# A change to a kernel

A Trainium2 kernel in raw Bass. Each change is traced through the code before it is run; then its result is given, and at the end why.

## The inputs

From the reference program:

~~~python
D_MODEL = 1024
BATCH = 1
SEQ = 256
DEPTH = 4
CHUNK = 64
N_MIXERS = 3
HEAD_DIM = 64
N_HEADS = D_MODEL // HEAD_DIM
D_FF = -(-8 * D_MODEL // (3 * 256)) * 256
RMS_EPS = 1e-6
ROPE_THETA = 10000.0
RW_DECAY_LORA = max(32, int(round(1.8 * D_MODEL ** 0.5 / 32)) * 32)
RW_AAA_LORA = max(32, int(round(1.8 * D_MODEL ** 0.5 / 32)) * 32)
RW_MV_LORA = max(32, int(round(1.3 * D_MODEL ** 0.5 / 32)) * 32)
RW_GATE_LORA = max(32, int(round(0.6 * D_MODEL ** 0.8 / 32)) * 32)
RW_GN_EPS = HEAD_DIM * 1e-5
SB_QBLOCK = 128
DS_TOPK_MAX = 256
DS_IDX_HEADS = 8
DS_IDX_DIM = 64
DS_QBLOCK = CHUNK
DS_IN_WIDTH = 3 * D_MODEL + DS_IDX_HEADS * DS_IDX_DIM + DS_IDX_DIM + DS_IDX_HEADS
N_RWKV = (DEPTH + 2) // 3
N_SB = (DEPTH + 1) // 3
N_DSA = DEPTH // 3
DEPTH_2 = 2
GRID_W = 64
CTX_LEN = 256
EPS = 1e-6
N_MOD = 9
D_FF_2 = 2816
CONV_A_W = 256
CONV_A_K = 3
SGU_W = 256
SGU_GROUPS = 4
SGU_GROUP_W = SGU_W // SGU_GROUPS
CHUNK_2 = 128
DA_HEADS = 4
DA_HEAD_DIM = 64
CONF_W = 256
def setup_inputs(seed=0):
    out = dict(first_inputs(seed))
    for name, value in second_inputs(seed + 1).items():
        if name != "x":
            out[name + "_2"] = value
    return out
def setup_inputs(seed=0):
    import zlib
    import numpy as np
    out = dict(_drawn_inputs(seed))
    spreads = {}
    factors = {'norm_mix': 3.098,
     'norm_ffn': 3.861,
     'rw_w1': 8.0,
     'rw_w2': 8.0,
     'rw_a0': 3.478,
     'rw_v0': 8.0,
     'rw_v1': 3.573,
     'rw_v2': 3.525,
     'rw_k_k': 5.325,
     'rw_k_a': 3.224,
     'rw_ln_w': 7.197,
     'rw_ln_b': 7.513,
     'ds_q_norm': 8.0,
     'ds_k_norm': 8.0,
     'norm_g_2': 4.588,
     'sgu_b_2': 56.1,
     'lam_p_2': 3.077,
     'subln_g_2': 200.0,
     'conf_db_2': 64.0,
     'conf_ln_g_2': 200.0,
     'conf_ln_b_2': 200.0,
     'final_g_2': 23.686}
    for name, (base, spread) in spreads.items():
        noise = np.random.default_rng([zlib.crc32(name.encode()), seed]).standard_normal(out[name].shape)
        drawn = base * np.exp(spread * noise) if base else spread * noise
        out[name] = jnp.asarray(drawn.astype(out[name].dtype))
    for name, factor in factors.items():
        out[name] = (out[name] * factor).astype(out[name].dtype)
    return out
~~~

## The kernel

This version passes the check below. Parts that the changes do not touch are left out, as marked.

~~~python
from contextlib import ExitStack, contextmanager
import numpy as np
import concourse.bass as bass
import concourse.mybir as mybir
F32 = mybir.dt.float32
F32R = mybir.dt.float32r
ACT = mybir.ActivationFunctionType
ALU = mybir.AluOpType
AX_X = mybir.AxisListType.X
P = 128
S = 256
TT = S // P
D = 1024
C = D // P
H = 16
DH = 64
# ... lines 17 to 19 left out
CHUNK = 64
NCH = S // CHUNK
L_W, L_A, L_G, L_V = 64, 64, 160, 32
# ... lines 23 to 30 left out
RING = 4
# ... lines 32 to 57 left out
    def after(self, eng, sem, n=1):
        have = self.at(eng, sem) + n
        self.start(eng, sem, have)
        if (sem, name_of(eng)) in self.turns:
            i, per = self.turns[sem, name_of(eng)]
            assert have > 0
            return i * per + have
        return have if have > 0 else None
# ... lines 66 to 93 left out
    return Projection(name, C, [(w, 0, 0, 1, 0, operand)], by_chunk=True)
def pair(name, w_a, col_a, kc_a, w_b, col_b, kc_b, n_out, operand_a, operand_b):
    return Projection(name, n_out // P, [(w_a, col_a, 0, kc_a, 0, operand_a), (w_b, col_b, 0, kc_b, 1, operand_b)])
def constants():
# ... lines 98 to 100 left out
    parts = {}
# ... lines 102 to 119 left out
    inv = (1.0 / (np.float32(10000.0) ** (np.arange(half, dtype=np.float32) / np.float32(half)))).astype(np.float32)
    ang = (np.arange(S, dtype=np.float32)[None, :] * inv[np.arange(P) % half][:, None]).astype(np.float32)
    parts["cos_head"], parts["sin_head"] = np.cos(ang), np.sin(ang)
    inv = (np.float32(10000.0) ** (-np.arange(nf, dtype=np.float32) / np.float32(nf))).astype(np.float32)
    grid = np.stack([np.arange(S) // 64, np.arange(S) % 64]).astype(np.float32)
    d = np.arange(P) % DA_D
    ang = (grid[d // (2 * nf)] * inv[d % nf][:, None]).astype(np.float32)
    parts["cos_axial"], parts["sin_axial"] = np.cos(ang), np.sin(ang)
# ... lines 128 to 141 stand in the diff
        a = np.asarray(a, np.float32)
        at[name] = (n, a.shape[1])
        cols.append(a)
        n += a.shape[1]
    return np.ascontiguousarray(np.concatenate(cols, axis=1)), at
def vector_rows():
    rows, at, n = [], {}, 0
# ... lines 149 to 151 left out
        at[name] = n
# ... lines 153 to 156 left out
    rows, at, n = [], {}, 0
    for name, k in (("conv_a_w_2", CA_K * D2), ("conf_dw_2", CF_K * D2), ("conf_db_2", D2),
                    ("conf_ln_g_2", D2), ("conf_ln_b_2", D2)):
        at[name] = n
# ... lines 161 to 163 left out
def build(nc, a, out, CONST_AT):
# ... lines 165 to 168 left out
    ADA_GROUPS = N_MOD * D // ADA_N
    ADA_FIRST = ADA_GROUPS - 4 * NCH
    ADA_SETS = 3
    with ExitStack() as ctx:
        place = [-(-nc.sbuf_base // 64) * 64]
        def sb(name, cols, dt=F32, at=None):
            off = place[0] if at is None else at
            t = nc.alloc_sbuf_tensor_at(name, [P, cols], dt, offset=off)
            if at is None:
                place[0] += -(-cols * 4 // 64) * 64
            return t
# ... lines 180 to 190 left out
        CTX = sb("CTX", C * S)
# ... lines 192 to 200 left out
        eps = sb("eps", 3)
        STD = sb("STD", S)
        RSTD = sb("RSTD", S)
        silu = [sb(f"silu{i}", S) for i in range(2)]
        hid = sb("hid", S)
        place[0] += (64 - place[0]) % 256
        w_at = []
        W = []
        for i in range(9):
            w_at.append(place[0])
            W.append(sb(f"W{i}", C * S))
        HH = sb("HH", FC * S, F32R, at=w_at[0])
        HL = sb("HL", FC * S, F32R, at=w_at[0] + FC * S * 4)
        OUTH = sb("OUTH", C * S, F32R, at=w_at[7])
        OUTL = sb("OUTL", C * S, F32R, at=w_at[8])
        SQSUM, SQLAST = (sb(f"sq{k}", S, at=w_at[5] + (C // 2 + k) * S * 4) for k in range(2))
        VF = sb("VF", C * S)
        l_at = place[0]
# ... lines 219 to 224 left out
        bank = [ctx.enter_context(nc.psum_tensor(f"bank{i}", [P, 512], F32)) for i in range(8)]
        def const(name):
            o, n = CONST_AT[name]
            return cst[:, o:o + n]
# ... lines 229 to 234 left out
        after, repeat = counts.after, counts.repeat
# ... lines 236 to 277 left out
        dve_step = sem("dve_step")
# ... lines 279 to 295 left out
        scan_in = sem("scan_in")
        gram_ready = sem("gram_ready")
        turned_ready = sem("turned_ready")
        turned_taken = sem("turned_taken")
        gram_taken = sem("gram_taken")
# ... lines 301 to 307 left out
        sol_taken = sem("sol_taken")
        chunk_out = sem("chunk_out")
        state_ready = sem("state_ready")
        y_taken = sem("y_taken")
        side_done = sem("side_done")
# ... lines 313 to 444 left out
        def steps_of(eng, g, per, step, peel=False, last_straight=False):
            full = g.steps // g.body
            first = 1 if peel or any(counts.at(eng, x) < 0 for x in per) else 0
            last = full - (1 if last_straight else 0)
# ... lines 449 to 474 left out
        def sp_direct(sp, name):
# ... lines 476 to 478 left out
            before = sum(x.n_panels for x in order[:order.index(g)] if not x.direct)
            for rnd in range(ADA_GROUPS):
                if rnd == 1:
                    sp.wait_ge(panels_done, before)
# ... lines 483 to 492 left out
        def sp_panels(sp, name):
# ... lines 494 to 496 left out
            def step(s, j):
                for k in range(g.pps):
                    slot = (g.p0 + j * g.pps + k) % RING
                    if behind_direct and isinstance(s, int) and s * g.pps + k < RING:
                        last = int(order[at - 1].name[3:]) * ADA_GROUPS * RING + RING * (ADA_GROUPS - ADA_SETS)
                        sp.wait_ge(direct_used, last + s * g.pps + k + 1)
# ... lines 503 to 518 left out
        def act_round(act, g, q):
            slot, n = (g.p0 + q) % RING, g.panels[q % g.pps][3] * g.width
            act.wait_ge(raw_landed[slot], after(act, raw_landed[slot], 16))
            act.activation(whi[slot][:, 0:n], raw[slot][:, 0:n], ACT.Copy).then_inc(hi_ready, 1)
        def act_panels(act, name, work=None, by_hand=False, then=None):
# ... lines 524 to 561 left out
        def act_prepare(act, host, s):
# ... lines 563 to 575 left out
            if (host, s) in ROOT_AT:
                act.wait_ge(sums_ready, after(act, sums_ready))
                act.activation(STD[:, :], bank[4][:, 0:S], ACT.Sqrt, bias=eps[:, 0:1], scale=1.0 / D).then_inc(std_ready, 1)
# ... lines 579 to 620 left out
        def act_high_parts(act, name, until):
            f = FFN[name]
            for c in range(high_made[0], until):
# ... lines 624 to 635 left out
                act.activation(AH_v[:, c, 0:S], xc, ACT.Copy, scale=f.gain(c)).then_inc(hi_part, 1)
# ... lines 637 to 757 left out
        def take_copy(dve, dst, scale=None):
            def take(s, j, banks):
                o = dst[:, bass.ds(s * S, S)]
                if scale is None:
                    dve.tensor_copy(o, banks[0][:, 0:S]).then_inc(bank_free, 1)
                else:
                    dve.tensor_scalar(o, banks[0][:, 0:S], scale, None, ALU.mult).then_inc(bank_free, 1)
            return take
        def take_tokens(dve, dst):
            def take(s, j, banks):
                for tt in range(TT):
                    dve.tensor_copy(dst[:, tt, bass.ds(s * S, S)], banks[tt][:, 0:S]).then_inc(bank_free, 1)
            return take
        def take_residual(dve, x, gate=None):
            def take(s, j, banks):
                o = x[:, bass.ds(s * S, S)]
                if gate is None:
                    dve.tensor_tensor(o, o, banks[0][:, 0:S], ALU.add).then_inc(bank_free, 1)
# ... lines 776 to 787 left out
        def act_norm(act, x, h=None, shift=None):
# ... lines 789 to 791 left out
            act.activation(STD[:, :], bank[4][:, 0:S], ACT.Sqrt, bias=eps[:, 0:1], scale=1.0 / D).then_inc(std_ready, 1)
            if h is None:
                return
            for c in range(C):
# ... lines 796 to 799 left out
                else:
                    act.activation(o, i, ACT.Copy).then_inc(hi_part, 1)
# ... lines 802 to 848 left out
        def act_ffn(act, name):
# ... lines 850 to 864 left out
            def gate(s, j, k):
                if k == 0 and isinstance(s, int) and s == 0:
                    act.wait_ge(sums_ready, after(act, sums_ready))
                    act.activation(STD[:, :], bank[4][:, 0:S], ACT.Sqrt, bias=eps[:, 0:1], scale=1.0 / D).then_inc(std_ready, 1)
# ... lines 869 to 888 left out
        def dve_ffn_explicit(dve, name):
            hidden = bank[5][:, 0:S]
            def take(s, j, banks):
                dve.wait_ge(silu_ready, after(dve, silu_ready))
                o = bass.ds(s * S, S)
                dve.tensor_tensor(hidden, silu[j % 2][:, :], banks[1][:, 0:S], ALU.mult).then_inc(bank_free, 2)
# ... lines 895 to 901 left out
        def dve_ffn(dve, name):
# ... lines 903 to 914 left out
            def step(s, j):
                banks = [bank[(g.t0 + j * g.tiles + t) % RING] for t in range(g.tiles)]
# ... lines 917 to 920 left out
                dve.tensor_tensor(bank[6][:, b * S:(b + 1) * S], banks[0][:, 0:S], RSTD[:, :], ALU.mult).then_inc(gate_ready, 1)
# ... lines 922 to 924 left out
                dve.tensor_tensor(up, banks[1][:, 0:S], RSTD[:, :], ALU.mult).then_inc(bank_free, 2)
# ... lines 926 to 954 left out
        def act_inverse_root(act, t):
            act.activation(t, t, ACT.Ln).then_inc(act_step, 1)
            act.wait_ge(act_step, after(act, act_step))
            act.activation(t, t, ACT.Exp, scale=-0.5).then_inc(root_ready, 1)
        offset = sb("offset", 4)
        log_probe = sb("log_probe", 1)
# ... lines 961 to 977 stand in the diff
        ADA_VISITS = (0, 3, 6, 9, 12, 15, 18, 20)
        CENTRE = sb("CENTRE", P, at=a_at)
        CENTRED, SPREAD = bank[0:4], bank[4:8]
        FIRST_TILES = 3
        cond = sb("cond", C * 32)
# ... lines 983 to 986 left out
        def lora_parts(layer):
            parts = [("w", RW_XB, lw1, L_W), ("a", RW_XB, la1, L_A)]
# ... lines 989 to 1024 left out
        def pe_lora_out(pe, part, act_known=False):
            name = part[0]
            banks = lora_banks(name)
# ... lines 1028 to 1059 left out
        def act_lora_out(act, part, j):
            name = part[0]
            dst = {"w": RW_CUM, "a": RW_A, "v": RW_XA, "g": RW_G}[name]
            banks = lora_banks(name)
# ... lines 1064 to 1078 left out
        def act_entry(act, layer):
            if layer:
# ... lines 1081 to 1083 left out
                act.activation(STD[:, :], bank[4][:, 0:S], ACT.Sqrt, bias=eps[:, 0:1], scale=1.0 / D).then_inc(std_ready, 1)
            tile = act_panels(act, f"rw{layer}.r", by_hand=True)
            def high(c):
                act.wait_ge(mixed_ready, after(act, mixed_ready))
                act.activation(AH_v[:, c, 0:S], rw_mixed(c), ACT.Copy).then_inc(hi_part, 1)
            for c in range(C):
# ... lines 1090 to 1092 left out
                act.activation(RW_H[:, c * S:(c + 1) * S], rw_h(c), ACT.Copy).then_inc(h_copied, 1)
# ... lines 1094 to 1153 left out
        def dve_take_r(dve, layer):
            dve.wait_ge(panels_done, after(dve, panels_done, C))
            for b in range(RING):
                dve.tensor_copy(RW_R[:, b * 2 * S:(b + 1) * 2 * S], bank[b][:, :]).then_inc(bank_free, 2)
            dve.wait_ge(bank_free, tiles_of(f"rw{layer}.r"))
        def act_rwkv(act, layer):
            j = layer // 3
            parts = lora_parts(layer)
# ... lines 1162 to 1170 left out
            act.wait_ge(lora_in, after(act, lora_in, len(parts)))
            for c in range(C):
                cs, scale = slice(c * S, (c + 1) * S), vec("rw_k_k", j, c)
# ... lines 1174 to 1180 left out
            act.wait_ge(lora_taken, after(act, lora_taken, 8 * len(parts)) - 8)
# ... lines 1182 to 1190 left out
            act.activation(RW_XB[:, :], RW_CUM[:, :], ACT.Exp, scale=DECAY).then_inc(exp_ready, 1)
            act.wait_ge(exp_ready, after(act, exp_ready))
            act.activation(RW_CUM[:, :], RW_CUM[:, :], ACT.Exp, scale=-DECAY).then_inc(exp_ready, 1)
            act.wait_ge(exp_ready, after(act, exp_ready))
            for s in range(4, C):
                tile(s)
            act_ada_rows(act, bank[0], ADA_FIRST)
# ... lines 1198 to 1207 stand in the diff
                    for h, banks in zip(HALF, INV_BANKS):
                        act.wait_ge(inv_half, after(act, inv_half))
                        o, i = IT[:, h], banks[0][:, h]
                        if lv == 5:
                            o, i = blocks(o, lv, 1), blocks(i, lv, 1)
                        act.activation(o, i, ACT.Copy).then_inc(inv_half_taken, 1)
                    if ch == 1 and lv < 5:
                        if lv == 1:
                            act.wait_ge(bonus_gated, after(act, bonus_gated))
                        for c in (2 * lv - 2, 2 * lv - 1):
                            cs = slice(c * S, (c + 1) * S)
                            op = act.activation(RW_G[:, cs], RW_G[:, cs], ACT.Copy, scale=vec("rw_ln_w", layer // 3, c))
                        if lv == 4:
                            op.then_inc(gate_scaled, 1)
# ... lines 1222 to 1228 stand in the diff
                                   OUT_BANKS[k][:, h].rearrange("p (c t) -> p c t", t=CHUNK),
                                   ACT.Copy).then_inc(y_taken if ch < NCH - 1 else head_in, 1)
                act_ada_place(act, layer // 3, ADA_BANK, ADA_FIRST + 4 * ch, 4)
            out_panels = G[f"rw{layer}.out"]
            pairs = [slice(2 * p * S, 2 * (p + 1) * S) for p in range(4)]
            def squared_pair(p):
                act.wait_ge(centred, after(act, centred))
                act.activation(RW_B[:, pairs[p]], CENTRED[p][:, :], ACT.Square).then_inc(centre_squares, 1)
# ... lines 1237 to 1246 left out
            for p in range(4):
                act.wait_ge(spread_ready, after(act, spread_ready))
                act.activation(SPREAD[p][:, :], SPREAD[p][:, :], ACT.Ln, bias=eps[:, 2:3], scale=1.0 / DH).then_inc(act_step, 1)
            for p in range(4):
                act.wait_ge(act_step, after(act, act_step))
                act.activation(SPREAD[p][:, :], SPREAD[p][:, :], ACT.Exp, scale=-0.5).then_inc(root_ready, 1)
            for p in range(4):
                act.wait_ge(y_gated, after(act, y_gated))
                act.activation(OUTH[:, pairs[p]], SPREAD[p][:, :], ACT.Copy).then_inc(hi_part, 1)
# ... lines 1256 to 1275 left out
        def act_ada_rows(act, ps, groups):
            act.wait_ge(direct_used, after(act, direct_used, RING * groups))
            act.activation(ada_tok[0:32 * groups, :], ps[0:32 * groups, :], ACT.Copy).then_inc(ada_rows, 1)
# ... lines 1279 to 1295 left out
        def pe_scan(pe, layer):
            V = rw_values(layer)
            halves = [[(c, slice(DH * hh, DH * hh + DH)) for c in range(C // 2 * h, C // 2 * (h + 1)) for hh in range(2)]
                      for h in range(2)]
            heads = halves[0] + halves[1]
            visits = [0]
            SIDES = (slice(0, DH), slice(DH, 2 * DH))
            def other(r):
                return SIDES[1 - r.start // DH]
            def fill():
                ch, v = visits[0] // VISITS, visits[0] % VISITS
# ... lines 1307 to 1314 left out
            pe.wait_ge(scan_in, after(pe, scan_in))
            pe.wait_ge(ada_ready, after(pe, ada_ready))
            for ch in range(NCH):
                def tok(t, c, r):
                    return t[r, c * S + ch * CHUNK:c * S + (ch + 1) * CHUNK]
                def sq(t, c, r):
                    return t[r, c * DH:(c + 1) * DH]
                last = ch == NCH - 1
                def straight(o, stat, mov, c):
                    for r in SIDES:
                        mm = pe.matmul(sq(o, c, r), stat(c, r), mov(c, r), start=True, stop=True)
                    return mm
                def crossed(o, stat, mov, c):
                    for r, x in zip(SIDES, SIDES[::-1]):
                        mm = pe.matmul(sq(o, c, x), stat(c, r), mov(c, r), start=True, stop=True)
                    return mm
                def of(t):
# ... lines 1332 to 1355 stand in the diff
                    mm.then_inc(side_done, 1)
# ... lines 1357 to 1381 stand in the diff
                                o, y = blocks(o, lv, 1), blocks(y, lv, 1)
                            mm = pe.matmul(o, sq(LOFF, c, r), y, start=True, stop=True)
                        mm.then_inc(inv_half, 1)
# ... lines 1385 to 1391 stand in the diff
                                           start=True, stop=True)
                            if lv < 5:
                                mm = pe.matmul(blocks(sq(INV_BANKS[h][2], c, r), lv, 0), sq(IT, c, r), blocks(sq(IX, c, r), lv, 0),
                                               start=True, stop=True)
                        mm.then_inc(inv_off, 1)
                pe.wait_ge(rhs_taken, after(pe, rhs_taken))
                for h in range(2):
                    fill()
                    pe.wait_ge(inv_taken, after(pe, inv_taken))
                    for c, r in halves[h]:
# ... lines 1402 to 1432 stand in the diff
        def pe_rwkv(pe, layer):
            parts = lora_parts(layer)
            pe_entry(pe, layer)
            if layer == 0:
                pe_small_tables(pe)
            pe.wait_ge(lora_landed, after(pe, lora_landed, 16 * (9 if layer else 7)))
            pe_lora(pe, parts[0], first=True)
# ... lines 1440 to 1485 left out
        def dve_scan(dve, layer):
            def masked(dst, src, mask):
                return dve.tensor_tensor(dst.rearrange("p (c t) -> p c t", t=DH), src.rearrange("p (c t) -> p c t", t=DH),
                                         const(mask).unsqueeze(1).to_broadcast([P, dst.shape[1] // DH, DH]), ALU.mult)
            def eye_minus(t):
                v = t.rearrange("p (c t) -> p c t", t=DH)
                return dve.scalar_tensor_tensor(v, v, -1.0, const("eye64").unsqueeze(1).to_broadcast([P, C, DH]),
                                                ALU.mult, ALU.add)
            wend = WEND[:, :].rearrange("p (c n) -> p c n", n=NCH)
            for ch in range(NCH):
# ... lines 1496 to 1515 stand in the diff
                        y, dy = blocks(IY[:, h], lv, 1), blocks(banks[1][:, h], lv, 1)
                        last = dve.tensor_tensor(y, y, dy, ALU.subtract)
                        if lv < 5:
                            x, dx = blocks(IX[:, h], lv, 0), blocks(banks[2][:, h], lv, 0)
                            dve.tensor_tensor(x, x, dx, ALU.subtract)
                            last = masked(LOFF[:, h], L_[:, h], f"lower{lv + 1}")
                        last.then_inc(inv_taken, 1)
# ... lines 1523 to 1536 left out
                for k, h in enumerate(HALF):
# ... lines 1538 to 1542 left out
                    if ch:
                        dve.tensor_tensor(STATE[:, h], STATE[:, h], src, ALU.add).then_inc(dve_step, 1)
                        dve.wait_ge(dve_step, after(dve, dve_step))
                        src = STATE[:, h]
                    dve.tensor_tensor(STATE[:, h].rearrange("p (c t) -> p c t", t=DH), src.rearrange("p (c t) -> p c t", t=DH),
                                      wend[:, cs, ch:ch + 1].to_broadcast([P, C // 2, DH]), ALU.mult).then_inc(state_ready, 1)
                    dve.wait_ge(state_ready, after(dve, state_ready))
            dve.wait_ge(head_in, after(dve, head_in, 2))
        def dve_rwkv(dve, layer):
# ... lines 1552 to 1560 left out
            mixed(3, RW_XB).then_inc(lora_in, 1)
# ... lines 1562 to 1569 left out
            mixed(4, RW_XB).then_inc(lora_in, 1)
# ... lines 1571 to 1583 left out
            mixed(5, RW_XB).then_inc(lora_in, 1)
# ... lines 1585 to 1605 left out
            dve.tensor_tensor(RW_K[:, :], t[:, :], RW_K[:, :], ALU.mult).then_inc(dve_step, 1)
# ... lines 1607 to 1625 left out
            tile(7)
            dve.wait_ge(bank_free, tiles_of(f"rw{layer}.v"))
            dve_heads(dve, lambda s, ps: dve.tensor_tensor(RW_BONUS[:, s], ps, V[:, s], ALU.mult)).then_inc(bonus_ready, 1)
            dve.wait_ge(lora_mid, after(dve, lora_mid, len(lora_parts(layer)) - 2))
            dve.wait_ge(exp_ready, after(dve, exp_ready))
            dve.wait_ge(exp_ready, after(dve, exp_ready))
# ... lines 1632 to 1640 stand in the diff
            pairs = [slice(2 * p * S, 2 * (p + 1) * S) for p in range(4)]
            dve.wait_ge(gate_scaled, after(dve, gate_scaled))
            for p in range(4):
                dve.wait_ge(centre_squares, after(dve, centre_squares))
                dve.tensor_tensor(yc[:, pairs[p]], CENTRED[p][:, :], RW_G[:, pairs[p]], ALU.mult).then_inc(centred_taken, 1)
            dve.wait_ge(centred_taken, after(dve, centred_taken, 4))
# ... lines 1647 to 1649 left out
            for p in range(4):
# ... lines 1651 to 1653 left out
                dve.tensor_tensor(SPREAD[p][:, :], SPREAD[p][:, :], RW_BONUS[:, pairs[p]], ALU.add).then_inc(y_gated, 1)
# ... lines 1655 to 1735 left out
        def act_sb(act):
# ... lines 1737 to 1740 left out
            def softplus(pair_):
# ... lines 1742 to 1744 left out
                for hd in pair_:
                    act.wait_ge(act_step, after(act, act_step))
                    act.activation(SB_SP[hd % 4], SB_SP[hd % 4], ACT.Exp, scale=-1.0).then_inc(act_step, 1)
# ... lines 1748 to 1764 left out
        def dve_sb(dve, layer):
# ... lines 1766 to 1768 left out
            def masked(hd):
                b = hd % 4
                dve.wait_ge(exps_ready, after(dve, exps_ready))
                ps = bank[SB_BANK[b]][:, 0:SB_N]
                dve.scalar_tensor_tensor(SB_SP[b], ps, 0.0, SB_SP[b], ALU.max, ALU.add).then_inc(dve_step, 1)
                dve.wait_ge(dve_step, after(dve, dve_step))
                dve.tensor_tensor(SB_MASKED[b], SB_SP[b], const("earlier"), ALU.mult).then_inc(later_in, 1)
                dve.tensor_tensor(SB_LOG[hd % 8], ps, SB_SP[b], ALU.subtract).then_inc(dve_step, 1)
                dve.wait_ge(dve_step, after(dve, dve_step))
                dve.wait_ge(later_in, after(dve, later_in))
# ... lines 1779 to 1782 left out
            def weights(hd):
                dve.wait_ge(att_raw, after(dve, att_raw))
                o = SB_LOG[hd % 8]
                dve.tensor_tensor(o, o, const("earlier"), ALU.mult).then_inc(att_ready, 1)
# ... lines 1787 to 1831 left out
        def sp_ds_small(sp):
            w = a["ds_w_in"][0]
            for k in range(2):
                sp.dma_start(
                    kiw[:, :].rearrange("p (c m) -> p c m", m=P)[:, :, k * DH:(k + 1) * DH],
                    w[:, DS_COLS:DS_COLS + DH].rearrange("(c p) m -> p c m", p=P)).then_inc(small_landed, 16)
            sp.dma_start(wiw[:, :].rearrange("p (c m) -> p c m", m=IDX_H),
                                         w[:, DS_COLS + DH:DS_COLS + DH + IDX_H].rearrange("(c p) m -> p c m", p=P)).then_inc(small_landed, 16)
        def pe_ds(pe):
# ... lines 1841 to 1852 left out
            def index(hd):
                r, c = head_rows(hd)
                if hd >= 4:
                    pe.wait_ge(idx_taken, after(pe, idx_taken))
                for qt in range(TT):
                    mm = pe.matmul(bank[4 + hd % 4][:, qt * S:(qt + 1) * S],
                                   DS_QI[r, c * S + qt * P:c * S + (qt + 1) * P], DS_QI[r, 4 * S:5 * S],
                                   start=True, stop=True)
                mm.then_inc(idx_ready, 1)
# ... lines 1862 to 1905 left out
            def turn(hd):
# ... lines 1907 to 1931 left out
        def act_ds(act):
# ... lines 1933 to 1940 left out
            def inverse_norms():
                for k in range(4):
                    act.wait_ge(ds_sums, after(act, ds_sums))
                    act.activation(bank[4 + k][:, :], bank[4 + k][:, :], ACT.Ln, bias=eps[:, 0:1],
                                   scale=1.0 / DH).then_inc(act_step, 1)
                for k in range(4):
                    act.wait_ge(act_step, after(act, act_step))
                    act.activation(bank[4 + k][:, :], bank[4 + k][:, :], ACT.Exp, scale=-0.5).then_inc(ds_roots, 1)
            def index(hd):
                act.wait_ge(idx_ready, after(act, idx_ready))
                o = bank[4 + hd % 4][:, :]
                act.activation(o, o, ACT.Relu).then_inc(idx_act, 1)
# ... lines 1953 to 1979 left out
            def turned(hd):
# ... lines 1981 to 1983 left out
                act.activation(DS_PT[hd % 2], bank[6 + hd % 2][:, :], ACT.Copy).then_inc(att_turned_taken, 1)
# ... lines 1985 to 1990 left out
        def dve_ds(dve, layer):
# ... lines 1992 to 2014 left out
            def index(hd):
                dve.wait_ge(idx_act, after(dve, idx_act))
                for qt in range(TT):
                    o = SC[:, qt * S:(qt + 1) * S]
                    op = dve.scalar_tensor_tensor(o, bank[4 + hd % 4][:, qt * S:(qt + 1) * S],
                                                  WI[:, qt * IDX_H + hd:qt * IDX_H + hd + 1], o, ALU.mult, ALU.add)
                op.then_inc(idx_taken, 1)
                dve.wait_ge(idx_taken, after(dve, idx_taken))
# ... lines 2023 to 2055 left out
            dve.tensor_scalar(WI[:, :], bank[5][:, 0:TT * IDX_H], IDX_H ** -0.5 * DH ** -0.5, None, ALU.mult).then_inc(dve_step, 1)
# ... lines 2057 to 2085 left out
            def logits(hd):
# ... lines 2087 to 2091 left out
                dve.scalar_tensor_tensor(l, bank[4 + hd % 2][:, :], DH ** -0.5, SEL, ALU.mult, ALU.add).then_inc(dve_step, 1)
# ... lines 2093 to 2158 left out
        def sp_setup(sp):
            sp.dma_start(cst[:, 0:IDENT], a["const"][:, 0:IDENT]).then_inc(const_landed, 16)
# ... lines 2161 to 2173 left out
        def sp_const_rest(sp):
            sp.dma_start(cst[:, IDENT:], a["const"][:, IDENT:]).then_inc(const_rest_landed, 16)
# ... lines 2176 to 2195 left out
        def pe_small_tables(pe):
# ... lines 2197 to 2199 left out
            pe.transpose(bank[5][:, 2 * NV2:2 * NV2 + 12], ROWS3[0:12, :], const("ident")[0:12, 0:12]).then_inc(vec_turned, 1)
# ... lines 2201 to 2230 left out
        def act_setup(act):
# ... lines 2232 to 2238 left out
            act.activation(X_SUMS, X_SUMS, ACT.Sqrt, bias=eps[:, 0:1], scale=1.0 / D).then_inc(std_ready, 1)
# ... lines 2240 to 2271 left out
        def pe_lambda(pe):
            pe.wait_ge(lam_in, after(pe, lam_in))
            pe.matmul(bank[6][:, 0:2], const("headones"), LAM[:, 2:4], start=True, stop=True).then_inc(lam_sums, 1)
# ... lines 2275 to 2284 left out
        def dve_modulation(dve, l):
            dve.wait_ge(ada_ready, (1 + NCH) * (l + 1))
# ... lines 2287 to 2341 left out
        def pe_ffn_turning(pe, name, turn=None):
# ... lines 2343 to 2358 left out
        def dve_ffn_turning(dve, name, l, turn=None):
# ... lines 2360 to 2388 left out
        def sp_gated_unit(sp, l):
# ... lines 2390 to 2392 left out
            for g in range(SG_G):
                sp.dma_start(SGB[DH * (g % 2):DH * (g % 2) + DH, (g // 2) * P:(g // 2 + 1) * P],
                                           a["sgu_b_2"][l, g].partition_broadcast(DH)).then_inc(sgu_landed, 16)
# ... lines 2396 to 2427 left out
        def pe_diff(pe, s):
            parts = keys_of(s)
# ... lines 2430 to 2440 left out
            def turn(u):
# ... lines 2442 to 2516 left out
        def pe_mix(pe, l, s):
# ... lines 2518 to 2557 left out
            scores, turn, output = pe_diff(pe, s)
            score_at, _, turn_at, output_at, last = unit_steps(s)
# ... lines 2560 to 2586 left out
        def act_mix(act, l, s):
# ... lines 2588 to 2631 left out
            score_at, _, turn_at, output_at, last = unit_steps(s)
# ... lines 2633 to 2669 left out
        def dve_mix(dve, l, s):
# ... lines 2671 to 2836 left out
            score_at, mix_at, _, output_at, last = unit_steps(s)
# ... lines 2838 to 3014 left out
    table, at = constants()
# ... lines 3016 to 3023 left out
~~~

## The check

Each version is built for the chip and then run in the instruction-level simulator with its race detector on. The run must end, and the outputs must be finite and agree with the reference within bounds. A version can fail by a data race, a semaphore race, a deadlock, NaN or inf, wrong values, a read of memory that it has not written, or a refusal by the build. The simulator fills memory that was never written with NaN and refuses most reads of bytes that still belong to an earlier tile. The race detector takes semaphore waits and drains, with what follows from them, as order. Queue order serves between TensorE's matmuls and transposes, except in the row-tile case below; on another engine it does not order a compute instruction's write after an earlier compute instruction's read, whatever the distance. It also counts as data races, when nothing orders them, two engines on one PSUM bank and 32-partition quadrant, reads included; two matmuls from different row tiles of one tiling mode into one bank and quadrant; and two Pool instructions in which different Q7 cores both read or both write the same 16 partitions, the cores being counted from each operand's start partition. A wait on an engine's compute instruction covers its earlier compute instructions. Most reads of SBUF or PSUM bytes last written under another tensor's name are refused, padding included.

## Change 1, to the kernel above

~~~diff
--- before.py
+++ after.py
@@ -128,14 +128,13 @@
     parts["earlier"] = np.concatenate([(st * P + p) < t[:, st * P:] for st in range(TT)], axis=1)
     parts["after"] = p > f
     j, i = np.arange(P)[:, None] % CHUNK, np.arange(CHUNK)[None, :]
-    parts["before"] = j < i
-    parts["upto"] = j <= i
     parts["below"] = j > i
     for lv in range(6):
         b = 2 ** lv
         parts[f"upper{lv}"] = ((j // b) % 2 == 0) & (i // b == j // b + 1)
         parts[f"lower{lv}"] = ((i // b) % 2 == 0) & (j // b == i // b + 1)
     parts["eye64"] = j == i
+    parts["past"] = np.concatenate([j < i, j <= i], axis=1)
     parts["carry"] = np.broadcast_to(t % CHUNK != 0, (P, S))
     at, cols, n = {}, [], 0
     for name, a in parts.items():
@@ -961,17 +960,21 @@
         LAM = sb("LAM", 8)
         RW_H, RW_D, RW_XA, RW_XB, RW_R, RW_K, RW_A, RW_CUM, RW_G = W[0], W[1], W[2], CTX, W[3], W[4], W[6], W[7], W[8]
         RW_T, KEPT = W[8], LAM
-        RW_Q, RW_P, RW_B, RW_C, RW_Y, RW_BONUS = W[3], W[0], W[1], W[4], W[6], W[2]
+        RW_Q, RW_P, RW_B, RW_Y, RW_BONUS = W[3], W[0], W[1], W[4], W[2]
         lora_wa, lora_g, lora_gv = silu[0], silu[1], hid
         WEND = sb("WEND", C * NCH)
         Q4 = 512
-        GBQ, GCP, GCQ = (CTX[:, k * Q4:(k + 1) * Q4] for k in range(3))
-        L_, VT, BT, CT = (W[7][:, k * Q4:(k + 1) * Q4] for k in range(4))
+        GPQ = [CTX[:, k * 2 * Q4:(k + 1) * 2 * Q4].rearrange("p (c k t) -> p c k t", k=2, t=DH) for k in range(2)]
+        PQ = sb("PQ", 4 * C * S, at=w_at[0])[:, :].rearrange("p (w n) -> p w n", w=4)[:, 0:4:3, :]
+        BC = sb("BC", 2 * C * S, at=w_at[6])[:, :].rearrange("p (c n s t) -> p c n s t", n=NCH, s=2, t=CHUNK)
         work = [sb(f"scan{k}", Q4, at=l_at + k * Q4 * 4) for k in range(7)]
-        IY, IX, IT, LOFF, RHS, SOL, STATE = (t[:, :] for t in work)
+        IY, IX, IT, LOFF, RHS, TBC1, STATE = (t[:, :] for t in work)
+        L_, VS, TBC = W[1][:, 0:Q4], [W[1][:, k * Q4:(k + 1) * Q4] for k in (1, 2)], [W[1][:, 3 * Q4:4 * Q4], TBC1]
+        PAST = const("past")
         KK_MIN = 1e-24
         HALF = [slice(h * Q4 // 2, (h + 1) * Q4 // 2) for h in range(2)]
-        INV_BANKS = [(bank[0], bank[1], bank[2]), (bank[3], bank[4], bank[6])]
+        INV_BANKS = [(bank[0], bank[3], bank[2]), (bank[1], bank[6], bank[4])]
+        GRAM_BANKS = [(bank[3], bank[2]), (bank[6], bank[4])]
         OUT_BANKS, STATE_BANKS = (bank[5], bank[4]), (bank[2], bank[6])
         ADA_BANK = bank[7]
         VISITS = 1 + 5 * 4 + 4
@@ -1198,10 +1201,13 @@
             act_lora_out(act, parts[-1], j)
             act_ada_place(act, layer // 3, bank[0], 0, ADA_FIRST)
             for ch in range(NCH):
-                for t, b in ((VT, 1), (BT, 1), (CT, 0)):
-                    if ch < NCH - 1 or t is VT:
-                        act.wait_ge(turned_ready, after(act, turned_ready))
-                        act.activation(t, bank[b][:, :], ACT.Copy).then_inc(turned_taken, 1)
+                act.wait_ge(turned_ready, after(act, turned_ready))
+                act.activation(VS[0][DH:P, :], bank[1][DH:P, :], ACT.Copy)
+                act.activation(VS[1][0:DH, :], bank[1][0:DH, :], ACT.Copy).then_inc(turned_taken, 1)
+                if ch < NCH - 1:
+                    act.wait_ge(turned_ready, after(act, turned_ready))
+                    act.activation(TBC[0], bank[1][:, :], ACT.Copy)
+                    act.activation(TBC[1], bank[0][:, :], ACT.Copy).then_inc(turned_taken, 1)
                 act.wait_ge(rhs_ready, after(act, rhs_ready))
                 act.activation(RHS, bank[5][:, :], ACT.Copy).then_inc(rhs_taken, 1)
                 for lv in range(1, 6):
@@ -1222,7 +1228,8 @@
                 act_ada_rows(act, ADA_BANK, 4)
                 for h, banks in zip(HALF, INV_BANKS):
                     act.wait_ge(sol_ready, after(act, sol_ready))
-                    act.activation(SOL[:, h], banks[0][:, h], ACT.Copy, scale=-1.0).then_inc(sol_taken, 1)
+                    for s, r in enumerate((slice(0, DH), slice(DH, P))):
+                        act.activation(VS[s][r, h], banks[0][r, h], ACT.Copy, scale=-1.0).then_inc(sol_taken, 1)
                 for k, h in enumerate(HALF):
                     act.wait_ge(chunk_out, after(act, chunk_out))
                     act.activation(v3(RW_Y)[:, k * C // 2:(k + 1) * C // 2, ch * CHUNK:(ch + 1) * CHUNK],
@@ -1332,24 +1339,24 @@
                     return lambda c, r: tok(t, c, r)
                 def eye(c, r):
                     return const("ident")[r, r]
+                def keys(c, r):
+                    return BC[r, c, ch].rearrange("p s t -> p (s t)")
+                def queries(c, r):
+                    return PQ[r, :, c * S + ch * CHUNK:c * S + (ch + 1) * CHUNK]
                 for c in range(C):
-                    mm = straight(bank[0], of(RW_P), of(RW_B), c)
+                    mm = straight(bank[0], of(RW_P), lambda c, r: BC[r, c, ch, SIDES.index(r), :], c)
                     turn = crossed(bank[1], of(V), eye, c)
                 mm.then_inc(gram_ready, 1)
                 turn.then_inc(turned_ready, 1)
-                if ch:
-                    pe.wait_ge(state_ready, after(pe, state_ready))
-                for c in range(C):
-                    straight(bank[3], of(RW_B), of(RW_P), c)
-                    mm = crossed(bank[2], of(RW_C), of(RW_P), c)
-                mm.then_inc(gram_ready, 1)
-                if ch:
-                    pe.wait_ge(state_ready, after(pe, state_ready))
-                    pe.wait_ge(y_taken, after(pe, y_taken, 2))
-                for c in range(C):
-                    straight(bank[6], of(RW_B), of(RW_Q), c)
-                    mm = crossed(bank[4], of(RW_C), of(RW_Q), c)
-                mm.then_inc(gram_ready, 1)
+                for h in range(2):
+                    if ch:
+                        pe.wait_ge(state_ready, after(pe, state_ready))
+                    if ch and h:
+                        pe.wait_ge(y_taken, after(pe, y_taken, 2))
+                    for c, r in halves[h]:
+                        mm = pe.matmul(GRAM_BANKS[h][SIDES.index(r)][:, c % 4 * P:(c % 4 + 1) * P], keys(c, r), queries(c, r),
+                                       start=True, stop=True)
+                    mm.then_inc(gram_ready, 1)
                 if ch:
                     for c, r in heads:
                         mm = pe.matmul(sq(bank[5], c, r), tok(RW_P, c, r), sq(STATE, c, r), start=c == 0, stop=False)
@@ -1357,25 +1364,23 @@
                 pe.wait_ge(turned_taken, after(pe, turned_taken))
                 pe.wait_ge(gram_taken, after(pe, gram_taken))
                 if not last:
-                    for c in range(C):
-                        mm = straight(bank[1], of(RW_B), eye, c)
-                        turn = crossed(bank[0], of(RW_C), eye, c)
+                    for c, r in heads:
+                        mm = pe.matmul(bank[1 - SIDES.index(r)][:, c * DH:(c + 1) * DH], keys(c, r), eye(c, r), start=True, stop=True)
                     mm.then_inc(turned_ready, 1)
-                    turn.then_inc(turned_ready, 1)
                 fill()
                 pe.wait_ge(gram_taken, after(pe, gram_taken, 2))
                 if ch:
                     pe.wait_ge(side_done, after(pe, side_done))
                 for c, r in heads:
-                    x = other(r)
-                    mm = pe.matmul(sq(bank[5], c, r), sq(GCP, c, x), sq(VT, c, x), start=not ch and c == 0, stop=c == C - 1)
+                    x, s = other(r), SIDES.index(r)
+                    mm = pe.matmul(sq(bank[5], c, r), GPQ[s][x, c, 0, :], sq(VS[s], c, x), start=not ch and c == 0, stop=c == C - 1)
                 mm.then_inc(rhs_ready, 1)
                 for lv in range(1, 6):
                     for h in range(2):
                         fill()
                         pe.wait_ge(inv_taken, after(pe, inv_taken))
                         if lv == 1 and h == 0 and not last:
-                            pe.wait_ge(turned_taken, after(pe, turned_taken, 2))
+                            pe.wait_ge(turned_taken, after(pe, turned_taken))
                         for c, r in halves[h]:
                             o, y = sq(INV_BANKS[h][0], c, r), sq(IY, c, r)
                             if lv == 5:
@@ -1385,7 +1390,7 @@
                     for h in range(2):
                         fill()
                         if lv == 1 and h == 1:
-                            pe.wait_ge(gram_taken, after(pe, gram_taken))
+                            pe.wait_ge(gram_taken, after(pe, gram_taken, 2))
                         pe.wait_ge(inv_half_taken, after(pe, inv_half_taken))
                         for c, r in halves[h]:
                             mm = pe.matmul(blocks(sq(INV_BANKS[h][1], c, r), lv, 1), sq(IX, c, r), blocks(sq(IT, c, r), lv, 1),
@@ -1402,31 +1407,25 @@
                         mm = pe.matmul(sq(INV_BANKS[h][0], c, r), sq(IY, c, r), sq(RHS, c, r), start=True, stop=True)
                     mm.then_inc(sol_ready, 1)
                 firsts, lasts = (0, C // 2), (C // 2 - 1, C - 1)
-                for h in range(2):
-                    for c in range(C // 2 * h, C // 2 * (h + 1)):
-                        if not last:
-                            for r in SIDES:
-                                x = other(r)
-                                mm = pe.matmul(sq(STATE_BANKS[h], c, r), sq(CT, c, x), sq(VT, c, x), start=c in firsts, stop=False)
-                        if ch:
-                            for r in SIDES:
-                                mm = pe.matmul(sq(OUT_BANKS[h], c, r), sq(STATE, c, r), tok(RW_Q, c, r), start=c in firsts, stop=False)
-                    mm.then_inc(side_done, 1)
-                for h in range(2):
-                    pe.wait_ge(side_done, after(pe, side_done))
-                    for c, r in halves[h]:
-                        x = other(r)
-                        mm = pe.matmul(sq(OUT_BANKS[h], c, r), sq(VT, c, x), sq(GCQ, c, x), start=not ch and c in firsts, stop=False)
-                    mm.then_inc(side_done, 1)
+                if ch:
+                    for h in range(2):
+                        for c, r in halves[h]:
+                            mm = pe.matmul(sq(OUT_BANKS[h], c, r), sq(STATE, c, r), tok(RW_Q, c, r), start=c in firsts, stop=False)
+                        mm.then_inc(side_done, 1)
                 for h in range(2):
                     fill()
-                    pe.wait_ge(side_done, after(pe, side_done))
-                    pe.wait_ge(sol_taken, after(pe, sol_taken))
+                    if ch:
+                        pe.wait_ge(side_done, after(pe, side_done))
+                    pe.wait_ge(sol_taken, after(pe, sol_taken, 2))
                     for c, r in halves[h]:
-                        mm = pe.matmul(sq(OUT_BANKS[h], c, r), sq(SOL, c, r), sq(GBQ, c, r), start=False, stop=c in lasts)
+                        s = SIDES.index(r)
+                        mm = pe.matmul(sq(OUT_BANKS[h], c, r), VS[s][:, c * DH:(c + 1) * DH], GPQ[s][:, c, 1, :],
+                                       start=not ch and c in firsts, stop=c in lasts)
                     if not last:
                         for c, r in halves[h]:
-                            mm = pe.matmul(sq(STATE_BANKS[h], c, r), sq(BT, c, r), sq(SOL, c, r), start=False, stop=c in lasts)
+                            s = SIDES.index(r)
+                            mm = pe.matmul(sq(STATE_BANKS[h], c, r), TBC[s][:, c * DH:(c + 1) * DH], VS[s][:, c * DH:(c + 1) * DH],
+                                           start=True, stop=True)
                     mm.then_inc(chunk_out, 1)
             assert visits[0] == NCH * VISITS
             pe.wait_ge(ada_ready, after(pe, ada_ready))
@@ -1496,20 +1495,26 @@
                 dve.wait_ge(gram_ready, after(dve, gram_ready))
                 masked(L_, bank[0][:, :], "below")
                 masked(IX, bank[0][:, :], "lower0").then_inc(gram_taken, 1)
-                dve.wait_ge(gram_ready, after(dve, gram_ready))
-                masked(IY, bank[3][:, :], "upper0").then_inc(dve_step, 1)
                 dve.wait_ge(gram_taken, after(dve, gram_taken))
                 eye_minus(IX)
+                for h in range(2):
+                    dve.wait_ge(gram_ready, after(dve, gram_ready))
+                    for s, r in enumerate((slice(0, DH), slice(DH, P))):
+                        g = GRAM_BANKS[h][s][r, :].rearrange("p (c k t) -> p c k t", k=2, t=DH)[:, :, 0, :]
+                        y = IY[r, HALF[h]].rearrange("p (c t) -> p c t", t=DH)
+                        op = dve.tensor_tensor(y, g, const("upper0")[r, :].unsqueeze(1).to_broadcast([DH, C // 2, DH]), ALU.mult)
+                op.then_inc(dve_step, 1)
                 dve.wait_ge(dve_step, after(dve, dve_step))
                 eye_minus(IY)
                 for h in HALF:
                     masked(LOFF[:, h], L_[:, h], "lower1").then_inc(inv_taken, 1)
-                masked(GCP, bank[2][:, :], "before").then_inc(gram_taken, 2)
-                dve.wait_ge(gram_ready, after(dve, gram_ready))
-                masked(GBQ, bank[6][:, :], "upto")
-                masked(GCQ, bank[4][:, :], "upto").then_inc(gram_taken, 1)
+                for h in range(2):
+                    for s in range(2):
+                        g = GRAM_BANKS[h][s][:, :].rearrange("p (c t) -> p c t", t=P)
+                        o = GPQ[s][:, h * C // 2:(h + 1) * C // 2].rearrange("p c k t -> p c (k t)")
+                        dve.tensor_tensor(o, g, PAST.unsqueeze(1).to_broadcast([P, C // 2, P]), ALU.mult).then_inc(gram_taken, 1)
                 dve.wait_ge(inv_taken, after(dve, inv_taken, 2))
-                dve.wait_ge(gram_taken, after(dve, gram_taken, 3))
+                dve.wait_ge(gram_taken, after(dve, gram_taken, 4))
                 for lv in range(1, 6):
                     for h, banks in zip(HALF, INV_BANKS):
                         dve.wait_ge(inv_off, after(dve, inv_off))
@@ -1632,9 +1637,13 @@
             g64 = [x[:, :].rearrange("p (g t) -> p g t", t=CHUNK) for x in (kk, RW_CUM)]
             dve.tensor_tensor(g64[0][:, :, 1:CHUNK], g64[0][:, :, 1:CHUNK], g64[1][:, :, 0:CHUNK - 1], ALU.mult)
             dve.tensor_copy(WEND[:, :].unsqueeze(2), g64[1][:, :, CHUNK - 1:CHUNK])
-            dve.tensor_tensor(RW_Q[:, :], RW_R[:, :], RW_CUM[:, :], ALU.mult)
-            dve.tensor_tensor(RW_C[:, :], RW_K[:, :], RW_XB[:, :], ALU.mult)
-            dve.tensor_tensor(b[:, :], b[:, :], RW_XB[:, :], ALU.mult).then_inc(scan_in, 1)
+            dve.tensor_tensor(RW_Q[:, :], RW_R[:, :], RW_CUM[:, :], ALU.mult).then_inc(dve_step, 1)
+            dve.wait_ge(dve_step, after(dve, dve_step))
+            for s, r in enumerate((slice(0, DH), slice(DH, P))):
+                for side, t in ((s, b), (1 - s, RW_K)):
+                    grown, t = (x[r, :].rearrange("p (c n t) -> p c n t", n=NCH, t=CHUNK) for x in (RW_XB, t))
+                    op = dve.tensor_tensor(BC[r, :, :, side, :], t, grown, ALU.mult)
+            op.then_inc(scan_in, 1)
             dve.wait_ge(scan_in, after(dve, scan_in))
             dve_scan(dve, layer)
             yc = RW_P
~~~

### Trace

1. Hunks in order.
 - Constants: `before` and `upto` go; `past`, 128 columns `[j < i, j <= i]`, comes in after `eye64`.
 - Names: `GPQ` is two 1024-column halves of `CTX`. `PQ` is a new tensor over W0..W3. `BC` is a new tensor over W6 and W7. `VS` and `TBC` sit in W1 and in work tile 5, `RW_Y` moves to W4, and `GRAM_BANKS` and `INV_BANKS` are rearranged.
 - ACT scan: V is copied to two half-partition places, TBC by two copies under one increment. The solution goes to `VS[s][r, h]` with `sol_taken` raised twice per half.
 - PE scan: combined gram matmuls (128x128 outputs), combined turns, K=128 output and state matmuls, with changed `gram_taken`, `turned_taken` and `side_done` waits.
 - DVE scan: IY is made from gram quarters; four GPQ writes each increment `gram_taken`.
 - DVE before the scan: `RW_Q`, then a wait, then four products into `BC`, the last raising `scan_in`.

2. Constants. The total width is unchanged (64 + 64 against 128). `PAST.unsqueeze(1).to_broadcast([P, 4, 128])` matches g, which is [128, 4, 128] from a 512-column bank. Whether another left-out line still names `before` or `upto` cannot be seen. Every printed use in the scan is replaced.

3. BC over W6 and W7. Does the first product destroy an operand still needed? `RW_CUM` is W7. Its last printed readers are the g64 product, the WEND copy and `RW_Q`, which increments `dve_step`. DVE waits on that before writing `BC`, and the wait covers the earlier instructions. The sources b, `RW_K` (W4) and `RW_XB` (CTX) lie outside W6 and W7. For s=0, r=0:64, side 0 gets b and side 1 gets K. For s=1, r=64:128, side 1 gets b and side 0 gets K. All four (partition half, side) quarters are written under the name `BC`, and `keys` reads them under `BC`, so the read is of that tensor's own data.

4. Gram geometry. `keys(c, r)` is [64, 128], and `queries(c, r)` is [64, 2, 64], so N is 128 and M is 128. Rows 0:64 go to `GRAM_BANKS[h][0]` and rows 64:128 to `GRAM_BANKS[h][1]`. For h=0 these are banks 3 and 2, for h=1 banks 6 and 4. Each row tile has its own bank, so no two row tiles meet in one quadrant. Columns `c % 4 * 128` fill 512. Each matmul is a complete group, so clearing bits with start=True harms nothing.

5. Under what name were the bytes of `queries` written? `PQ = sb("PQ", 4 * C * S, at=w_at[0])` allocates a separate tensor named "PQ" at W0's offset. The slice `0:4:3` picks w=0 and w=3. Each W is 2048 columns, 8192 bytes, a multiple of 64, so w=3 is exactly W3. The address is right. The writer of w=3 is `dve.tensor_tensor(RW_Q[:, :], RW_R[:, :], RW_CUM[:, :], ALU.mult)`, with `RW_Q = W[3]`, so the bytes were last written under "W3". The printed `RW_P` is W[0]. No printed line writes anything through `PQ`.

6. The first reader runs at ch=0, h=0, c=0, r=0:64: `pe.matmul(GRAM_BANKS[0][0][:, 0:128], keys(0, r), queries(0, r), ...)`. Its moving operand covers columns 0:64 of w=0 and of w=3 under "PQ". PE has passed `scan_in`, so order is no objection. The check's naming rule is: most reads of bytes last written under another tensor's name are refused. Nothing between the RW_Q write and this read rewrites W3 under PQ; only the BC products stand between, in W6 and W7. This read is refused on every schedule.

7. Remaining places: GPQ readiness. Per chunk DVE raises `gram_taken` by 1 (IX), then for h=0 s=0, h=0 s=1, h=1 s=0, h=1 s=1. At ch=0 the values are 1, 2, 3, 4, 5. PE waits for 1 before the turns, then `after(pe, gram_taken, 2)`, so 3. At 3 only c=0..3 of GPQ is written. The next loop is `for c, r in heads`, c=0..7, and reads `GPQ[s][x, c, 0, :]`. At c=4 its columns 512:576 belong to the h=1 write, which raises 4 or 5. The following two-count wait comes only at lv=1, h=1, after this loop. Before the loop the other printed wait is PE's own `side_done`, and only for ch > 0. So PE reads and DVE writes the same CTX bytes without order. This is a real second fault. A few lines of `fill` are left out, but no printed line closes it.

8. Placement of values. `crossed(bank[1], of(V), eye, c)` puts head 0's V on partitions 64:128, and ACT copies these to `VS[0][DH:P]`. The solution of r=0:64 goes to `VS[0][0:64]`. In `TBC[0]`, from bank 1, partitions 0:64 are b turned and 64:128 are K turned, so the K=128 sum pairs b with the solution and K with V. Side 1 mirrors this. The arithmetic agrees with the former separate products.

9. Counts. `sol_taken` rises by 2 per half and is waited by 2. `turned_taken` rises by 1 and then 1, and PE waits 1 and 1. `gram_taken` totals 5 on both sides, and `gram_ready` is 3 raised and 3 waited. `side_done` for ch > 0 is raised 1 + 2 and waited 1 + 2; at ch=0 neither happens. No deadlock arises from these.

10. L_ and VS over W1. b lives in W1 (`RW_B`) and is last read by the BC products. DVE waits on `scan_in` before writing `L_`, and ACT's first VS write follows `turned_ready`, raised by PE after `scan_in`. Both W1 uses are ordered. L_, VS and TBC[0] are also slices of W1 itself, so their name is consistent.

11. Weighing. Two faults stand: the PQ read of W3's bytes, and the missing order for the upper half of GPQ. The PQ read comes first, at the first combined gram matmul of chunk 0, before any `rhs` product, and does not depend on timing. The race is the runner-up if the alias were accepted. The forecast is a refused read of another tensor's data.

Verdict before the run: it reads memory that it has not written, or goes out of bounds (chance of passing: 4 in 100).

### Result

The version read memory that it had not written, or went out of bounds.

~~~text
RuntimeError: Attempt to read data for sbuf tensor PQ_113 (id: 70) accessed memory that's potentially conflicting with
  - W0_84 (line 175, 
~~~

## Trying a fix

Steps 5 and 6 found this: the message's `PQ_113` is the alias `PQ`, and `W0_84`, where the text is cut, is `RW_P`'s writer name. Reading each operand under its own name cures it without touching left-out writers. Step 7's missing `GPQ` wait is mended too.

~~~diff
--- before.py
+++ after.py
@@ -966,5 +966,4 @@
         Q4 = 512
         GPQ = [CTX[:, k * 2 * Q4:(k + 1) * 2 * Q4].rearrange("p (c k t) -> p c k t", k=2, t=DH) for k in range(2)]
-        PQ = sb("PQ", 4 * C * S, at=w_at[0])[:, :].rearrange("p (w n) -> p w n", w=4)[:, 0:4:3, :]
         BC = sb("BC", 2 * C * S, at=w_at[6])[:, :].rearrange("p (c n s t) -> p c n s t", n=NCH, s=2, t=CHUNK)
         work = [sb(f"scan{k}", Q4, at=l_at + k * Q4 * 4) for k in range(7)]
@@ -1342,6 +1341,4 @@
                 def keys(c, r):
                     return BC[r, c, ch].rearrange("p s t -> p (s t)")
-                def queries(c, r):
-                    return PQ[r, :, c * S + ch * CHUNK:c * S + (ch + 1) * CHUNK]
                 for c in range(C):
                     mm = straight(bank[0], of(RW_P), lambda c, r: BC[r, c, ch, SIDES.index(r), :], c)
@@ -1355,6 +1352,8 @@
                         pe.wait_ge(y_taken, after(pe, y_taken, 2))
                     for c, r in halves[h]:
-                        mm = pe.matmul(GRAM_BANKS[h][SIDES.index(r)][:, c % 4 * P:(c % 4 + 1) * P], keys(c, r), queries(c, r),
-                                       start=True, stop=True)
+                        for k, t in enumerate((RW_P, RW_Q)):
+                            o = c % 4 * P + k * DH
+                            mm = pe.matmul(GRAM_BANKS[h][SIDES.index(r)][:, o:o + DH], keys(c, r), tok(t, c, r),
+                                           start=True, stop=True)
                     mm.then_inc(gram_ready, 1)
                 if ch:
@@ -1369,5 +1368,5 @@
                     mm.then_inc(turned_ready, 1)
                 fill()
-                pe.wait_ge(gram_taken, after(pe, gram_taken, 2))
+                pe.wait_ge(gram_taken, after(pe, gram_taken, 4))
                 if ch:
                     pe.wait_ge(side_done, after(pe, side_done))
@@ -1390,6 +1389,4 @@
                     for h in range(2):
                         fill()
-                        if lv == 1 and h == 1:
-                            pe.wait_ge(gram_taken, after(pe, gram_taken, 2))
                         pe.wait_ge(inv_half_taken, after(pe, inv_half_taken))
                         for c, r in halves[h]:
~~~

The gram matmuls now read W0 and W3 under their own names, and fill the same 128 columns as two complete 64-column groups from one row tile. PE takes `gram_taken` as 1 + 4, matching DVE's five raises, before any `GPQ` read; DVE needs nothing from PE between those raises, so no deadlock follows. The remaining risk is a hidden fault in left-out users of the moved places W1, W4, W6 and W7, which is moderate. Chance of passing: 77 in 100.

The patched version passed the check.

The run confirms that the patched version passes; it was not run on a chip, and no run tested the `gram_taken` hunks alone. The naming refusal is removed by separate W0 and W3 reads, which gives up the joined moving operand; the `GPQ` race is cured. A second two-count wait at c=4 would also do. The forecast's "DVE needs nothing from PE between those raises" is false: two `gram_ready` waits follow the first raise, but PE raises the `gram_ready` counts for both before it waits for `gram_taken`.

## Why change 1 failed

The deciding rule stands in the check: most reads of bytes last written under another tensor's name are refused, and the matmul's read through `PQ` is one of them. Before the change each gram matmul into banks 3, 2, 6 and 4 took its moving operand from `RW_P` or `RW_Q`, under the name of its writer. By the code, a chip would read the intended values here, since the address is right and `scan_in` orders the writes before the read. For this fault only the checker objects.

The trace in hindsight. The forecast was right. Steps 5 and 6 decided it.

Step 7 is false in "the other printed wait is PE's own `side_done`": `pe.wait_ge(turned_taken, after(pe, turned_taken))` also stands before that loop. It waits on ACT, which has not waited for DVE's `GPQ` writes of that chunk before this increment, so it does not order them. The step's count of 3 of 5 holds. That race was not run by itself, since the refusal came first. The patched version lacks it, waiting 1 + 4 = 5 before the loop.

Step 10 guesses that `b` is W1, since its binding is left out. Step 7 leaves part of `fill` unseen. Step 6 is false in "only the BC products stand between": PE also issues the matmuls into `bank[0]` and `bank[1]` before that read. None of them writes W0 or W3, so the step's conclusion holds.

To carry over. When a change lays a new tensor over existing ones to read two of them in a single operand, check under which name each byte was last written, even where address and order are right. When a write that one loop over all heads reads is split into halves, as `GCP` was into the `GPQ` writes, check that a wait or an explicit drain that covers each half's write comes before the first read of that half.
